# A change to a kernel

A Trainium2 kernel in raw Bass. Each change is traced through the code before it is run; then its result is given, and at the end why.

## The inputs

From the reference program:

~~~python
D_MODEL = 1024
BATCH = 1
SEQ = 512
DEPTH = 2
CHUNK = 64
Q_BLOCK = 128
EPS = 1e-6
SSD_HEAD_DIM = 64
SSD_WIDTH = D_MODEL // 2
SSD_HEADS = SSD_WIDTH // SSD_HEAD_DIM
SSD_GROUPS = 2
SSD_STATE = 64
CONV_WIDTH = 4
XBC_WIDTH = SSD_WIDTH + 2 * SSD_GROUPS * SSD_STATE
POOL_WINDOWS = (2, 4, 8, 16)
POOL_GROUPS = len(POOL_WINDOWS)
POOL_WIDTH = D_MODEL // 4
POOL_GROUP_DIM = POOL_WIDTH // POOL_GROUPS
SB_HEAD_DIM = 64
SB_WIDTH = D_MODEL // 4
SB_HEADS = SB_WIDTH // SB_HEAD_DIM
MIX_WIDTH = SSD_WIDTH + POOL_WIDTH + SB_WIDTH
IN_WIDTH = SSD_WIDTH + XBC_WIDTH + SSD_HEADS + POOL_WIDTH + 3 * SB_WIDTH
PEER_HEADS = 8
PEER_TOPK = 16
N_KEYS = 128
N_EXPERTS = N_KEYS * N_KEYS
PEER_QDIM = 256
PEER_HALF = PEER_QDIM // 2
PEER_BLOCK = 128
kernel_name = "hybrid_ssd_pool_stickbreak_peer"
_drawn_inputs = setup_inputs
def setup_inputs(seed: int = 0):
    key = jax.random.key(seed)
    ks = jax.random.split(key, 22)
    L, D = DEPTH, D_MODEL
    f32 = jnp.float32
    nrm = jax.random.normal
    dt0 = jnp.exp(jax.random.uniform(ks[9], (L, SSD_HEADS), f32,
                                     float(np.log(1e-3)), float(np.log(1e-1))))
    return {
        'x': nrm(ks[0], (BATCH, SEQ, D), f32),
        'c': nrm(ks[1], (BATCH, D), f32),
        'ada_w': nrm(ks[2], (L, D, 6 * D), f32) * (0.5 * D ** -0.5),
        'ada_b': nrm(ks[3], (L, 6 * D), f32) * 0.01,
        'mix_norm_g': 1.0 + 0.05 * nrm(ks[4], (L, D), f32),
        'ffn_norm_g': 1.0 + 0.05 * nrm(ks[5], (L, D), f32),
        'w_in': nrm(ks[6], (L, D, IN_WIDTH), f32) * D ** -0.5,
        'conv_w': nrm(ks[7], (L, CONV_WIDTH, XBC_WIDTH), f32) * CONV_WIDTH ** -0.5,
        'conv_b': nrm(ks[8], (L, XBC_WIDTH), f32) * 0.01,
        'dt_bias': dt0 + jnp.log(-jnp.expm1(-dt0)),
        'a_log': jnp.log(jax.random.uniform(ks[10], (L, SSD_HEADS), f32, 1.0, 16.0)),
        'd_skip': 1.0 + 0.05 * nrm(ks[11], (L, SSD_HEADS), f32),
        'ssd_norm_g': 1.0 + 0.05 * nrm(ks[12], (L, SSD_WIDTH), f32),
        'pool_w': nrm(ks[13], (L, POOL_GROUPS, POOL_GROUP_DIM, POOL_GROUP_DIM), f32) * POOL_GROUP_DIM ** -0.5,
        'pool_scale': 1.0 + 0.1 * nrm(ks[14], (L, POOL_WIDTH), f32),
        'w_out': nrm(ks[15], (L, MIX_WIDTH, D), f32) * MIX_WIDTH ** -0.5,
        'peer_wq': nrm(ks[16], (L, D, PEER_HEADS * PEER_QDIM), f32) * D ** -0.5,
        'peer_keys': nrm(ks[17], (L, PEER_HEADS, 2, N_KEYS, PEER_HALF), f32) * PEER_HALF ** -0.5,
        'peer_u': nrm(ks[18], (L, N_EXPERTS, D), f32) * D ** -0.5,
        'peer_v': nrm(ks[19], (L, N_EXPERTS, D), f32),
        'final_norm_g': 1.0 + 0.05 * nrm(ks[20], (D,), f32),
    }
def setup_inputs(seed=0):
    import zlib
    import numpy as np
    out = dict(_drawn_inputs(seed))
    spreads = {}
    factors = {'conv_b': 3.489}
    for name, (base, spread) in spreads.items():
        noise = np.random.default_rng([zlib.crc32(name.encode()), seed]).standard_normal(out[name].shape)
        drawn = base * np.exp(spread * noise) if base else spread * noise
        out[name] = jnp.asarray(drawn.astype(out[name].dtype))
    for name, factor in factors.items():
        out[name] = (out[name] * factor).astype(out[name].dtype)
    return out
~~~

## The kernel

This version passes the check below. Parts that the changes do not touch are left out, as marked.

~~~python
from contextlib import ExitStack, contextmanager
import concourse.bass as bass
from concourse import mybir
F32 = mybir.dt.float32
F32R = mybir.dt.float32r
U32 = mybir.dt.uint32
ALU = mybir.AluOpType
ACT = mybir.ActivationFunctionType
AX = mybir.AxisListType
P = 128
LAYERS = 2
D = 1024
KT = D // P
T = 512
NT = T // P
EPS = 1e-6
HEADS = 8
HD = 64
SB_HEADS = 4
XS0, B0, C0, XP0, Z0, Q0, K0, V0 = 0, 4, 5, 6, 8, 12, 14, 16
N_IN = 18
DT_TILE = 8
LOOSE = XP0
N_OUT = KT
N_Q = 16
N_KEYS = 128
OUT0 = N_IN
WQ0 = OUT0 + N_OUT
U0 = WQ0 + N_Q
EV0 = U0 + N_KEYS
STREAM = EV0 + N_KEYS
TAKEN = EV0
assert EV0 % 2 == 0 and U0 % 2 == 0 and WQ0 % 2 == 0 and OUT0 % 2 == 0
PAD = 16
PJW = PAD + T
ADA_W = 6 * D * KT // N_KEYS
ADA_BLOCKS = 6 * D // ADA_W
ADA_ROWS = KT // 2
ADA_TERMS = ADA_BLOCKS * KT
assert ADA_BLOCKS == N_KEYS // 8 and ADA_TERMS == N_KEYS
SEGS = 16
PH = 8
TOPK = 16
HK = PH * TOPK
assert HK == P
GROUP = 4
GROUPS = N_KEYS // GROUP
GCHUNK = 64
GCHUNKS = T // GCHUNK
QUAD = 4
QUADS = T // QUAD
G_PICK = 3
G_GATE0 = NT * G_PICK
TILE_QUADS = 2
G_GATE = QUADS // (TILE_QUADS * GROUP)
G_REST0 = G_GATE0 + G_GATE
G_CHUNK = GCHUNK // (QUAD * TILE_QUADS * GROUP)
assert G_REST0 + 2 <= GROUPS
PARAMS = [("ada_b", 48), ("g_mix", KT), ("g_ffn", KT), ("conv_w", 24), ("conv_b", 6), ("ssd_g", 4),
          ("pool_scale", 2), ("d_skip", 4), ("dt_bias", HEADS), ("a_log", HEADS),
          ("w_dt", KT * HEADS), ("pool_w", 2 * P)]
PCOL = {}
_c = 0
for _n, _w in PARAMS:
    PCOL[_n] = (_c, _w)
    _c += _w
NPAR = _c
DVE_STEPS = 460
HI_PARTS = 2 * KT + 2
ACT_STEPS = 8
class Steps:
    def __init__(self, eng, sem, settled=None):
        self.eng, self.sem, self.settled, self.base, self.n = eng, sem, settled, 0, 0
    def settle(self):
        self.eng.sem_inc(self.settled, 1)
    def link(self, ins):
        ins.then_inc(self.sem, 1)
        self.n += 1
        self.eng.wait_ge(self.sem, self.base + self.n)
    @contextmanager
    def loop(self, i, times, per):
        base, n = self.base, self.n
        self.base, self.n = base + n + i * per, 0
        yield
        assert self.n == per, (self.n, per)
        self.base, self.n = base, n + times * per
def build(nc, xT, cT, final_g, adaw, wst, params, keysT, g_dram, a_dram, outT):
    ctx = ExitStack()
    with ctx:
        def sb(name, shape, dt=F32, where=ctx):
            return where.enter_context(nc.sbuf_tensor(name, shape, dt))
        def sem(name):
            return ctx.enter_context(nc.semaphore(name))
# ... lines 94 to 97 left out
        ones = sb("ones", [P, P])
# ... lines 99 to 104 left out
        mod = sb("mod", [P, 6, KT])
        gs = sb("gs", [P, 2, KT])
        hH = sb("hH", [P, KT, T], F32R)
        hL = sb("hL", [P, KT, T], F32R)
# ... lines 109 to 111 left out
        tiny = sb("tiny", [P, 16, 32])
        def pcol(name, n=None):
            a, w = PCOL[name]
            return par[:, a:a + w]
        mixer = ExitStack()
        pj = sb("pj", [P, N_IN, PJW], where=mixer)
        h32 = sb("h32", [P, KT, T], where=mixer)
        nrm = sb("nrm", [P, 4, T], where=mixer)
        W4 = [T - P * i for i in range(NT)]
        O4 = [sum(W4[:i]) for i in range(NT)]
        WA = sum(W4)
        scan = ExitStack()
        xbc = sb("xbc", [P, 6, T], where=scan)
        xdt = sb("xdt", [P, NT, T], where=scan)
        y_tok = sb("y_tok", [P, NT, T], where=scan)
# ... lines 127 to 143 left out
        pool_c = sb("pool_c", [P, 2, PJW], where=pools)
        pooled = sb("pooled", [P, 2, T], where=pools)
        pools.close()
        nlk = [sb(f"nlk{s}", [P, WA], where=mixer) for s in range(2)]
        arg = [sb(f"arg{s}", [P, WA], where=mixer) for s in range(2)]
        mixer.close()
        mixed = h32
        router = ExitStack()
# ... lines 152 to 191 left out
        ada_acc = sb("ada_acc", [P, 6 * D], where=late)
        late.close()
        bank = [ctx.enter_context(nc.psum_tensor(f"bank{i}", [P, T], F32)) for i in range(8)]
# ... lines 195 to 202 left out
        s_adam = sem("modulation_done")
# ... lines 204 to 216 left out
        s_rhs = sem("rhs_ready")
        s_dve = sem("dve_steps")
# ... lines 219 to 245 left out
        s_ygv = sem("y_gated")
        s_ysq = sem("y_squares_ready")
        s_yss = sem("y_square_sum_done")
        s_yvar = sem("y_variance_ready")
        s_ymix = sem("y_and_pool_mixed_ready")
        s_yroot = sem("y_root_ready")
# ... lines 252 to 255 left out
        s_vtv = sem("v_tokens_ready")
# ... lines 257 to 286 left out
        def _(sp):
# ... lines 288 to 290 left out
            def load_w(l, n, s):
                sp.dma_start(w_raw[:, s, :], wst[l, n]).then_inc(s_raw[s], 16)
            def next_w(l, n, s):
                sp.wait_ge(s_wh, l * STREAM + n + 1)
                sp.wait_ge(s_wl, l * STREAM + n + 1)
                load_w(l, n + 2, s)
            def store_act(l, p, s):
                sp.wait_ge(s_taken, l * TAKEN + p * 2 + (U0 + 4))
                sp.dma_start(a_dram[p], act_out[:, s, :, :]).then_inc(s_ast[s], 16)
            def load_group(l, g, h, s):
                for q in range(2):
                    sp.wait_ge(s_ast[q], (l * GROUPS + g + 2) * 16)
                sp.dma_start(act_in[s][:, :, :, :], a_dram[bass.ds(g * 2, 2)].rearrange("q p b t -> p q b t")
                             ).then_inc(s_ain[s], 16)
                sp.dma_start(gates[s][:, :, :, :],
                             g_dram[:, :, bass.ds(g * GROUP, GROUP), :].rearrange("c p b t -> p c b t")
                             ).then_inc(s_gin[s], 16)
            def load_ada(src, cb, half, slot):
                sp.dma_start(ada_buf[:, slot, :, :], adaw[src, cb * 2 + half]).then_inc(s_ada[slot], 16)
            for c in range(4):
# ... lines 311 to 315 left out
            with sp.Fori(0, LAYERS) as l:
# ... lines 317 to 323 left out
                with sp.Fori(0, N_OUT // 2) as i:
                    for s in range(2):
                        next_w(l, i * 2 + OUT0 + s, s)
                sp.wait_ge(s_rhs, l * 3 + 2)
                sp.dma_start(keys[:, :, :], keysT[l]).then_inc(s_keys, 16)
                with sp.Fori(0, N_Q // 2) as i:
                    for s in range(2):
                        next_w(l, i * 2 + WQ0 + s, s)
                def groups(first, times):
                    with sp.Fori(first, first + times) as g:
                        for s in range(2):
                            for j in range(2):
                                next_w(l, g * GROUP + (U0 + 2 + 2 * s + j), j)
                            store_act(l, g * 2 + s, s)
                next_w(l, U0, 0)
                next_w(l, U0 + 1, 1)
                groups(0, GROUPS - 2)
                for s in range(2):
                    sp.wait_ge(s_gst[s], (l * (GCHUNKS // 2) + GCHUNKS // 2) * 16)
                for s in range(2):
                    load_group(l, s, 0, s)
                    load_ada(l, 0, s, s)
                groups(GROUPS - 2, 1)
                for j in range(2):
                    next_w(l, (EV0 - 2) + j, j)
                store_act(l, N_KEYS // 2 - 2, 0)
# ... lines 350 to 364 left out
        def _(pool):
            pool.memset(ones[:, :], 1.0).then_inc(s_const, 1)
            pool.memset(ident[:, :], 0.0).then_inc(s_const, 1)
            pool.memset(tri_le[:, :], 1.0).then_inc(s_const, 1)
            pool.memset(tri_ge[:, :], 1.0).then_inc(s_const, 1)
            pool.memset(tri_lt[:, :], 1.0).then_inc(s_const, 1)
            pool.iota(iota[:, :], pattern=[[1, P]], base=0, channel_multiplier=0,
                      allow_small_or_imprecise_dtypes=True).then_inc(s_const, 1)
            pool.iota(inv_count[:, :, :], pattern=[[0, 2], [1, T]], base=1, channel_multiplier=0,
                      allow_small_or_imprecise_dtypes=True).then_inc(s_const, 1)
            pool.wait_ge(s_const, 7)
            pool.affine_select(out=ident[:, :], in_=ident[:, :], compare_op=ALU.not_equal, fill=1.0,
                               base=0, pattern=[[-1, P]], channel_multiplier=1).then_inc(s_const, 1)
            pool.affine_select(out=tri_le[:, :], in_=tri_le[:, :], compare_op=ALU.is_ge, fill=0.0,
                               base=0, pattern=[[1, P]], channel_multiplier=-1).then_inc(s_const, 1)
            pool.affine_select(out=tri_ge[:, :], in_=tri_ge[:, :], compare_op=ALU.is_ge, fill=0.0,
                               base=0, pattern=[[-1, P]], channel_multiplier=1).then_inc(s_const, 1)
            pool.affine_select(out=tri_lt[:, :], in_=tri_lt[:, :], compare_op=ALU.is_gt, fill=0.0,
                               base=0, pattern=[[1, P]], channel_multiplier=-1).then_inc(s_const, 1)
        @block.scalar
        def _(act):
            steps = Steps(act, s_act)
            def hi(l, half, s, n=None):
                act.wait_ge(s_raw[s], (l * (STREAM // 2) + half + 1) * 16)
                if n is not None:
                    act.wait_ge(s_tile, l * STREAM + n + 1)
                nc.scalar.activation(w_hi[s][:, :, :].rearrange("p a b -> p (a b)"), w_raw[:, s, :],
                                     ACT.Copy).then_inc(s_wh, 1)
            def norm_squares(k0, k1):
                nc.scalar.activation(h32[:, k0:k1, :], x[:, k0:k1, :], ACT.Square).then_inc(s_sq, 1)
            def root(sem_in, val, src, dst, sem_out):
                act.wait_ge(sem_in, val)
                nc.scalar.activation(dst, src, ACT.Sqrt).then_inc(sem_out, 1)
            def normed_hi(l, which):
                for k in range(KT):
                    act.wait_ge(s_nrm, l * 2 * KT + (which * KT + k + 1))
                    nc.scalar.activation(hH[:, k, :], h32[:, k, :], ACT.Identity,
                                         bias=mod[:, 3 * which, k:k + 1]).then_inc(s_hh, 1)
            act.wait_ge(s_in, 48)
            nc.scalar.activation(tiny[:, 0, 0:KT], cond[:, :], ACT.Silu).then_inc(s_cond, 1)
            with act.Fori(0, LAYERS) as l:
# ... lines 406 to 413 left out
                def in_tile(half, s, n, fn=ACT.Copy):
                    hi(l, half + 1, s, n)
                    nc.scalar.activation(pj[:, n, PAD:PJW], bank[s][:, :], fn).then_inc(s_taken, 1)
# ... lines 417 to 419 left out
                for n in range(LOOSE, N_IN):
                    in_tile(n // 2, n % 2, n, ACT.Silu if Z0 <= n < Z0 + 4 else ACT.Copy)
                    if LOOSE < n <= LOOSE + 6:
                        j = n - LOOSE - 1
                        act.wait_ge(s_conv, l * 6 + j + 1)
                        nc.scalar.activation(xbc[:, j, :], xbc[:, j, :], ACT.Silu).then_inc(s_xbc, 1)
                    if n == DT_TILE + 1:
                        act.wait_ge(s_dt1, l + 1)
                        nc.scalar.activation(tiny[:, 3, :], tiny[:, 2, :], ACT.Exp)
                        nc.scalar.activation(tiny[:, 4, 0:HEADS], pcol("a_log"), ACT.Exp).then_inc(s_dt2, 1)
                        act.wait_ge(s_dt3, l + 1)
                        nc.scalar.activation(tiny[:, 6, :], tiny[:, 5, :], ACT.Ln).then_inc(s_dt4, 1)
# ... lines 432 to 436 left out
                    for g in range(2):
                        act.wait_ge(s_seg, l * 8 + tt * 2 + g + 1)
                        nc.scalar.activation(seg[:, g, :], seg[:, g, :], ACT.Exp).then_inc(s_exp, 1)
                act.wait_ge(s_ygv, l * 4 + 4)
                nc.scalar.activation(y_tok[:, :, :], xbc[:, 0:4, :], ACT.Square).then_inc(s_ysq, 1)
                root(s_yvar, l * 2 + 1, nrm[:, 0, :], nrm[:, 1, :], s_yroot)
                root(s_yvar, l * 2 + 2, nrm[:, 0, :], nrm[:, 1, :], s_yroot)
                def att_logs(h):
                    act.wait_ge(s_zv, l * 4 + h + 1)
                    if h >= 1:
                        act.wait_ge(s_nlk, l * 4 + h)
                    steps.link(nc.scalar.activation(ez[:, :], zs[h % 2][:, :], ACT.Abs))
                    steps.link(nc.scalar.activation(ez[:, :], ez[:, :], ACT.Exp, scale=-1.0))
                    nc.scalar.activation(ez[:, :], ez[:, :], ACT.Ln, bias=ones[:, 0:1]).then_inc(s_lg, 1)
                att_logs(0)
                act.wait_ge(s_ymix, l + 1)
                nc.scalar.activation(hH[:, 0:6, :], mixed[:, 0:6, :], ACT.Copy).then_inc(s_hh, 1)
                att_logs(1)
                for h in range(SB_HEADS):
                    act.wait_ge(s_arg, l * 4 + h + 1)
                    nc.scalar.activation(arg[h % 2][:, :], arg[h % 2][:, :], ACT.Exp).then_inc(s_w, 1)
                    if h + 2 < SB_HEADS:
                        att_logs(h + 2)
                act.wait_ge(s_ayv, l * 4 + 4)
                nc.scalar.activation(hH[:, 6:8, :], mixed[:, 6:8, :], ACT.Copy).then_inc(s_hh, 1)
                for n in range(N_OUT):
                    hi(l, n // 2 + (OUT0 // 2 + 1), n % 2, OUT0 + n)
                    if n % 2 == 1:
                        act.wait_ge(s_rhs, l * 3 + 2)
                        if n >= 3:
                            act.wait_ge(s_taken, l * TAKEN + (OUT0 + n - 2 + 3))
                            norm_squares(n - 3, n - 1)
                act.wait_ge(s_taken, l * TAKEN + WQ0 + 2)
                norm_squares(N_OUT - 2, N_OUT)
                root(s_var, l * 2 + 2, nrm[:, 0, :], nrm[:, 1, :], s_root)
# ... lines 472 to 477 left out
                def u_block(g, j):
                    hi(l, g * (GROUP // 2) + (U0 // 2 + j // 2 + 1), j % 2, g * GROUP + (U0 + j))
                    if j % 2 == 0:
                        act.wait_ge(s_ast[j // 2], (l * GROUPS + g + 1) * 16)
                    nc.scalar.activation(act_out[:, j // 2, j % 2, :], bank[j % 2][:, :], ACT.Gelu).then_inc(s_taken, 1)
                with act.Fori(0, NT) as tt:
# ... lines 484 to 489 left out
                    nc.scalar.activation(idxT[:, :, bass.ds(tt * P, P)],
                                         bank[2][:, 0:3 * P].rearrange("p (a b) -> p a b", a=3),
                                         ACT.Copy).then_inc(s_idx, 1)
                def store_chunk(c2, s, first):
                    if not first:
                        act.wait_ge(s_gst[s], (l * (GCHUNKS // 2) + c2) * 16)
# ... lines 496 to 525 left out
        def _(pe):
            mm = nc.tensor.matmul
            steps = Steps(pe, None, s_pset)
            def project(l, n, s):
                pe.wait_ge(s_wh, l * STREAM + n + 1)
                pe.wait_ge(s_wl, l * STREAM + n + 1)
                pe.wait_ge(s_taken, l * TAKEN + n + 1)
                for k in range(KT):
                    for a, b in ((w_hi, hH), (w_hi, hL), (w_lo, hH)):
                        last = mm(bank[s][:, :], a[s][:, k, :], b[:, k, :],
                                  start=(k == 0 and a is w_hi and b is hH),
                                  stop=(k == KT - 1 and a is w_lo))
                last.then_inc(s_tile, 1)
            def norm_sum(first):
                for k in range(KT):
                    if k % 2 == 0:
                        pe.wait_ge(s_sq, first + k // 2 + 1)
                    last = mm(bank[2][:, :], ones[:, :], h32[:, k, :], start=(k == 0), stop=(k == KT - 1))
                last.then_inc(s_ssum, 1)
# ... lines 545 to 551 left out
            pe.wait_ge(s_const, 11)
            pe.wait_ge(s_cond, 1)
            with pe.Fori(0, LAYERS) as l:
                def modulation(first, last_col):
                    for c in range(first, last_col):
                        ins = mm(bank[3][:, c:c + 1], ada_acc[:, c * P:(c + 1) * P], ones[:, 0:1], start=True, stop=True)
                    ins.then_inc(s_adam, 1)
                pe.wait_ge(s_adat, (l + 1) * ADA_TERMS)
                pe.wait_ge(s_gate, l + 1)
                modulation(0, 24)
                norm_sum(l * KT)
                modulation(24, 48)
                pe.wait_ge(s_rhs, l * 3 + 1)
                steps.settle()
                with pe.Fori(0, DT_TILE // 2) as i:
                    for s in range(2):
                        project(l, i * 2 + s, s)
                pe.wait_ge(s_h32, l + 1)
                w_dt = pcol("w_dt").rearrange("p (k h) -> p k h", k=KT)
                for tt in range(NT):
                    for k in range(KT):
# ... lines 573 to 579 left out
                mm(bank[5][:, 0:32], tri_le[:, :], tiny[:, 7, :], start=True, stop=True)
                mm(bank[5][:, 32:64], ones[:, :], tiny[:, 7, :], start=True, stop=True).then_inc(s_acs, 1)
                pe.wait_ge(s_pool, l + 1)
                pw = pcol("pool_w").rearrange("p (j c) -> p j c", j=2)
# ... lines 584 to 613 left out
                def decay_rows(tt, g):
                    for h in range(4):
                        last = mm(bank[7 if g == 0 else 2][:, h * P:(h + 1) * P],
                                  dta[:, tt, 4 * g + h:4 * g + h + 1].broadcast_to([P, P]), tri_le[:, :],
                                  start=True, stop=True)
                    last.then_inc(s_r, 1)
# ... lines 620 to 658 left out
                def att_scores(h):
                    r = slice(64 * (h % 2), 64 * (h % 2) + 64)
                    if h >= 1:
                        pe.wait_ge(s_zv, l * 4 + h)
                    for i in range(NT):
                        b, o = zb[i]
                        last = mm(bank[b][:, o:o + W4[i]], pj[r, K0 + h // 2, PAD + i * P:PAD + (i + 1) * P],
                                  pj[r, Q0 + h // 2, PAD + i * P:PJW], start=True, stop=True)
                    last.then_inc(s_z, 1)
                def att_sums(h):
                    pe.wait_ge(s_nlk, l * 4 + h + 1)
                    if h >= 1:
                        pe.wait_ge(s_arg, l * 4 + h)
                    for i in range(NT):
                        b, o = cb[i]
                        for j in range(i, NT):
                            last = mm(bank[b][:, o + (j - i) * P:o + W4[i]], tri_ge[:, :] if j == i else ones[:, :],
                                      nlk[h % 2][:, O4[j]:O4[j] + W4[j]], start=(j == i), stop=(j == NT - 1))
                    last.then_inc(s_cum, 1)
                def att_out(h):
                    r = slice(64 * (h % 2), 64 * (h % 2) + 64)
                    pe.wait_ge(s_wm, l * 4 + h + 1)
                    if h >= 2:
                        pe.wait_ge(s_ayv, l * 4 + h - 1)
                    for i in range(NT):
                        last = mm(bank[h % 2][r, i * P:T], v_tok[:, i, h * HD:(h + 1) * HD],
                                  arg[h % 2][:, O4[i]:O4[i] + W4[i]], start=(i == 0), stop=(i == NT - 1))
                    last.then_inc(s_ay, 1)
                pe.wait_ge(s_ygv, l * 4 + 4)
                att_scores(0)
                pe.wait_ge(s_ysq, l + 1)
                for g in range(2):
                    for k in range(2):
                        last = mm(bank[6 + g][:, :], ones[:, :], y_tok[:, 2 * g + k, :], start=(k == 0), stop=(k == 1))
                    last.then_inc(s_yss, 1)
                att_scores(1)
                pe.wait_ge(s_ymix, l + 1)
                pe.wait_ge(s_vtv, l + 1)
                for h in range(SB_HEADS):
                    att_sums(h)
                    if h + 2 < SB_HEADS:
                        att_scores(h + 2)
                    if h >= 1:
                        att_out(h - 1)
                att_out(SB_HEADS - 1)
                pe.wait_ge(s_rhs, l * 3 + 2)
                steps.settle()
                with pe.Fori(0, N_OUT // 2) as i:
                    for s in range(2):
                        project(l, i * 2 + (OUT0 + s), s)
                norm_sum(l * KT + KT // 2)
                pe.wait_ge(s_rhs, l * 3 + 3)
                pe.wait_ge(s_keys, (l + 1) * 16)
                steps.settle()
                def scores(n, s):
                    pe.wait_ge(s_taken, l * TAKEN + n + (WQ0 + 3))
                    pe.wait_ge(s_scv, l * N_Q + n + 1)
                    for tt in range(NT):
                        last = mm(bank[2 + s][:, tt * P:(tt + 1) * P], qT[:, s, tt * P:(tt + 1) * P],
                                  keys[:, bass.ds(n, 1), :].rearrange("p a b -> p (a b)"),
                                  start=True, stop=True)
                    last.then_inc(s_sc, 1)
                project(l, WQ0, 0)
                with pe.Fori(0, N_Q // 2 - 1) as i:
                    for s in range(2):
                        project(l, i * 2 + (WQ0 + s + 1), 1 - s)
# ... lines 725 to 748 left out
                with pe.Fori(G_REST0, GROUPS) as g:
                    for j in range(GROUP):
                        project(l, g * GROUP + (U0 + j), j % 2)
                def v_block(b, j, first=False, final=False):
                    pe.wait_ge(s_wh, l * STREAM + b + (EV0 + 1))
                    pe.wait_ge(s_wl, l * STREAM + b + (EV0 + 1))
                    pe.wait_ge(s_coef, l * N_KEYS + b + 1)
                    for k in range(KT):
                        for w, c in ((w_hi, c_hi), (w_hi, c_lo), (w_lo, c_hi)):
                            last = mm(bank[k][:, :], w[j % 2][:, k, :], c[:, j, :],
                                      start=(first and w is w_hi and c is c_hi), stop=(final and w is w_lo))
                        if final and k < KT - 1:
                            last.then_inc(s_out, 1)
                    last.then_inc(s_tile, 1)
# ... lines 763 to 773 left out
        def _(dve):
            steps = Steps(dve, s_dve, s_dset)
            link = steps.link
            v = nc.vector
            def lo(l, half, s, n=None):
                if n is not None:
                    dve.wait_ge(s_tile, l * STREAM + n + 1)
                dve.wait_ge(s_wh, l * STREAM + half * 2 + (s + 1))
                v.tensor_tensor(w_lo[s][:, :, :].rearrange("p a b -> p (a b)"), w_raw[:, s, :],
                                w_hi[s][:, :, :].rearrange("p a b -> p (a b)").bitcast(F32),
                                ALU.subtract).then_inc(s_wl, 1)
            def inv_root(psum, count, sem_var, sem_root, root_val):
                v.tensor_scalar(nrm[:, 0, :], psum, 1.0 / count, EPS, ALU.mult, ALU.add).then_inc(sem_var, 1)
                dve.wait_ge(sem_root, root_val)
                link(v.reciprocal(nrm[:, 2, :], nrm[:, 1, :]))
                link(v.tensor_tensor(nrm[:, 3, :], nrm[:, 2, :], nrm[:, 2, :], ALU.mult))
                link(v.tensor_tensor(nrm[:, 3, :], nrm[:, 3, :], nrm[:, 0, :], ALU.mult))
                link(v.tensor_scalar(nrm[:, 3, :], nrm[:, 3, :], -0.5, 1.5, ALU.mult, ALU.add))
                link(v.tensor_tensor(nrm[:, 2, :], nrm[:, 2, :], nrm[:, 3, :], ALU.mult))
            def normed(l, which):
                dve.wait_ge(s_ssum, l * 2 + which + 1)
                inv_root(bank[2][:, :], D, s_var, s_root, l * 2 + which + 1)
            def modulated(l, which):
                for k in range(KT):
                    v.scalar_tensor_tensor(h32[:, k, :], x[:, k, :], gs[:, which, k:k + 1], nrm[:, 2, :],
                                           ALU.mult, ALU.mult).then_inc(s_nrm, 1)
                for k in range(KT):
                    dve.wait_ge(s_hh, l * HI_PARTS + (which * (KT + 2) + k + 1))
                    ins = v.scalar_tensor_tensor(hL[:, k, :], h32[:, k, :], mod[:, 3 * which, k:k + 1],
                                                 hH[:, k, :].bitcast(F32), ALU.add, ALU.subtract)
                ins.then_inc(s_rhs, 1)
            dve.wait_ge(s_const, 11)
            for j, p0, w in ((0, 0, 2), (0, 64, 4), (1, 0, 8), (1, 64, 16)):
                ins = v.tensor_scalar(inv_count[p0:p0 + 64, j, :], inv_count[p0:p0 + 64, j, :], float(w), None, ALU.min)
# ... lines 808 to 813 left out
            def ada_term(done, chunks_in, cb, k, slot):
                q = k % ADA_ROWS
                if q == 0:
                    dve.wait_ge(s_ada[slot], chunks_in)
                acc = ada_acc[:, bass.ds(cb * ADA_W, ADA_W)]
                w, c = ada_buf[:, slot, q, :], tiny[:, 0, k:k + 1]
                if k == 0:
                    ins = v.tensor_scalar(acc, w, c, None, ALU.mult)
                else:
                    dve.wait_ge(s_adat, done)
                    ins = v.scalar_tensor_tensor(acc, w, c, acc, ALU.mult, ALU.add)
                ins.then_inc(s_adat, 1)
# ... lines 826 to 830 left out
            with dve.Fori(0, LAYERS) as l:
# ... lines 832 to 834 left out
                dve.wait_ge(s_par, (l + 1) * 16)
                v.memset(pj[:, :, 0:PAD], 0.0)
                normed(l, 0)
                dve.wait_ge(s_adam, l * 2 + 2)
                link(v.tensor_tensor(mod[:, :, :].rearrange("p a b -> p (a b)"), bank[3][:, 0:48], pcol("ada_b"), ALU.add))
                for w, name in ((0, "g_mix"), (1, "g_ffn")):
                    ins = v.scalar_tensor_tensor(gs[:, w, :], mod[:, 3 * w + 1, :], 1.0, pcol(name), ALU.add, ALU.mult)
                link(ins)
                modulated(l, 0)
                dve.wait_ge(s_rhs, l * 3 + 1)
                for k in range(KT):
                    ins = v.tensor_scalar(h32[:, k, :], h32[:, k, :], mod[:, 0, k:k + 1], None, ALU.add)
                ins.then_inc(s_h32, 1)
                q = lambda n: tiny[:, n, :]
                def in_lo(half, s, n):
                    lo(l, half + 1, s, n)
                def conv(j):
                    dve.wait_ge(s_taken, l * TAKEN + (XS0 + j + 3))
                    src = lambda w: pj[:, XS0 + j, PAD - 3 + w:PJW - 3 + w]
                    link(v.tensor_scalar(xbc[:, j, :], src(0), cw[:, j, 0:1], pcol("conv_b")[:, j:j + 1],
                                         ALU.mult, ALU.add))
                    for w in (1, 2):
                        link(v.scalar_tensor_tensor(xbc[:, j, :], src(w), cw[:, j, w:w + 1], xbc[:, j, :],
                                                    ALU.mult, ALU.add))
                    v.scalar_tensor_tensor(xbc[:, j, :], src(3), cw[:, j, 3:4], xbc[:, j, :],
                                           ALU.mult, ALU.add).then_inc(s_conv, 1)
                def time_step():
                    dve.wait_ge(s_dtm, l + 1)
                    bias = pcol("dt_bias").unsqueeze(1).broadcast_to([P, NT, HEADS])
                    link(v.tensor_tensor(q(1).rearrange("p (t h) -> p t h", t=NT),
                                         bank[4][:, 0:32].rearrange("p (t h) -> p t h", t=NT), bias, ALU.add))
                    v.scalar_tensor_tensor(q(2), q(1), -1.0, q(1), ALU.mult, ALU.min).then_inc(s_dt1, 1)
                    dve.wait_ge(s_dt2, l + 1)
                    v.tensor_scalar(q(5), q(3), 1.0, None, ALU.add).then_inc(s_dt3, 1)
                    dve.wait_ge(s_dt4, l + 1)
                    link(v.tensor_scalar(q(14), q(5), -1.0, None, ALU.add))
                    link(v.tensor_scalar(q(15), q(14), 0.0, None, ALU.is_equal))
                    link(v.tensor_tensor(q(14), q(14), q(15), ALU.add))
                    link(v.tensor_tensor(q(15), q(6), q(15), ALU.add))
                    link(v.reciprocal(q(14), q(14)))
                    link(v.tensor_tensor(q(15), q(15), q(14), ALU.mult))
                    link(v.tensor_tensor(q(15), q(15), q(3), ALU.mult))
                    link(v.scalar_tensor_tensor(q(1), q(1), 0.0, q(15), ALU.max, ALU.add))
                    ea = tiny[:, 4, 0:HEADS].unsqueeze(1).broadcast_to([P, NT, HEADS])
                    v.scalar_tensor_tensor(q(7).rearrange("p (t h) -> p t h", t=NT),
                                           q(1).rearrange("p (t h) -> p t h", t=NT), -1.0, ea,
                                           ALU.mult, ALU.mult).then_inc(s_dta, 1)
# ... lines 882 to 886 left out
                for n in range(LOOSE, N_IN):
                    in_lo(n // 2, n % 2, n)
                    if n < LOOSE + 6:
                        conv(n - LOOSE)
                    if n == DT_TILE:
                        time_step()
                    if n == LOOSE + 6:
                        dve.wait_ge(s_taken, l * TAKEN + (XP0 + 1 + 3))
                        link(v.tensor_tensor(pool_a[:, :, 1:], xp[:, :, 1:], xp[:, :, :PJW - 1], ALU.add))
# ... lines 896 to 905 left out
                    if n == LOOSE + 9:
                        v.tensor_tensor(pooled[:, :, :], pooled[:, :, :], xp[:, :, PAD:], ALU.subtract).then_inc(s_pool, 1)
                dve.wait_ge(s_acs, l + 1)
                link(v.tensor_copy(q(8), bank[5][:, 0:32]))
                v.tensor_copy(q(12), bank[5][:, 32:64])
                v.tensor_tensor(q(10), bank[5][:, 32:64], q(8), ALU.subtract).then_inc(s_acv, 1)
                dve.wait_ge(s_pm, l + 1)
                for j in range(2):
                    ins = v.tensor_scalar(mixed[:, 4 + j, :], bank[6 + j][:, :], pcol("pool_scale")[:, j:j + 1], None, ALU.mult)
                ins.then_inc(s_pmv, 1)
                def by_head(n, tt):
                    return tiny[:, n, tt * HEADS:(tt + 1) * HEADS].unsqueeze(2).broadcast_to([P, HEADS, HD])
                def heads(ap):
                    return ap.rearrange("p (h c) -> p h c", c=HD)
# ... lines 920 to 926 left out
                for j in range(2):
                    ins = v.tensor_copy(v_tok[:, :, j * P:(j + 1) * P], bank[j][:, :].rearrange("p (t c) -> p t c", t=NT))
                ins.then_inc(s_vtv, 1)
                for g in range(2):
                    dve.wait_ge(s_cb, l * 2 + g + 1)
# ... lines 932 to 936 left out
                for tt in range(NT):
# ... lines 938 to 971 left out
                    if tt == 0:
                        v.tensor_copy(y_tok[:, tt, :], bank[3][:, :]).then_inc(s_yv, 1)
                    else:
                        for g in range(2):
                            ins = v.tensor_tensor(heads(y_tok[:, tt, g * 256:(g + 1) * 256]), heads(bank[4 + 2 * g][:, 0:256]),
                                                  by_head(9, tt)[:, 4 * g:4 * g + 4, :], ALU.mult)
                        link(ins)
                        v.tensor_tensor(y_tok[:, tt, :], y_tok[:, tt, :], bank[3][:, :], ALU.add).then_inc(s_yv, 1)
                dve.wait_ge(s_taken, l * TAKEN + N_IN + 2)
                for j in range(4):
                    dve.wait_ge(s_yt, l * 4 + j + 1)
                    link(v.scalar_tensor_tensor(xbc[:, j, :], xbc[:, j, :], pcol("d_skip")[:, j:j + 1],
                                                bank[2 + j][:, :], ALU.mult, ALU.add))
                    v.tensor_tensor(xbc[:, j, :], xbc[:, j, :], pj[:, Z0 + j, PAD:PJW], ALU.mult).then_inc(s_ygv, 1)
                def att_scaled(h):
                    dve.wait_ge(s_z, l * 4 + h + 1)
                    for b, n, o in ((2, 512, 0), (3, 384, 512), (4, 384, 896)):
                        ins = v.tensor_scalar(zs[h % 2][:, o:o + n], bank[b][:, 0:n], HD ** -0.5, None, ALU.mult)
                    ins.then_inc(s_zv, 1)
                def att_keep(h):
                    dve.wait_ge(s_lg, l * 4 + h + 1)
                    lk = nlk[h % 2]
                    link(v.scalar_tensor_tensor(lk[:, :], zs[h % 2][:, :], 0.0, ez[:, :], ALU.max, ALU.add))
                    for i in range(NT):
                        ins = v.tensor_tensor(lk[:, O4[i]:O4[i] + P], lk[:, O4[i]:O4[i] + P], tri_lt[:, :], ALU.mult)
                    ins.then_inc(s_nlk, 1)
                def att_taken(h):
                    r = slice(64 * (h % 2), 64 * (h % 2) + 64)
                    dve.wait_ge(s_ay, l * 4 + h + 1)
                    v.tensor_copy(mixed[r, 6 + h // 2, :], bank[h % 2][r, :]).then_inc(s_ayv, 1)
                att_scaled(0)
                for g in range(2):
                    dve.wait_ge(s_yss, l * 2 + g + 1)
                    inv_root(bank[6 + g][:, :], 2 * P, s_yvar, s_yroot, l * 2 + g + 1)
                    for j in (2 * g, 2 * g + 1):
                        ins = v.scalar_tensor_tensor(mixed[:, j, :], xbc[:, j, :], pcol("ssd_g")[:, j:j + 1],
                                                     nrm[:, 2, :], ALU.mult, ALU.mult)
                    if g == 0:
                        link(ins)
                    else:
                        ins.then_inc(s_ymix, 1)
                att_scaled(1)
                dve.wait_ge(s_ymix, l + 1)
                att_keep(0)
                att_keep(1)
                for h in range(SB_HEADS):
                    w = arg[h % 2]
# ... lines 1019 to 1040 left out
                v.tensor_tensor(hL[:, 6:8, :], mixed[:, 6:8, :], hH[:, 6:8, :].bitcast(F32),
                                ALU.subtract).then_inc(s_rhs, 1)
                with dve.Fori(0, N_OUT // 2) as i:
                    for s in range(2):
# ... lines 1045 to 1047 left out
                        v.scalar_tensor_tensor(xk, bank[s][:, :], mod[:, 2, bass.ds(k, 1)], xk,
                                               ALU.mult, ALU.add).then_inc(s_taken, 1)
                normed(l, 1)
                modulated(l, 1)
# ... lines 1052 to 1078 left out
                def u_lo(g, j):
                    lo(l, g * (GROUP // 2) + (U0 // 2 + j // 2 + 1), j % 2, g * GROUP + (U0 + j))
                with dve.Fori(0, NT) as tt:
                    with steps.loop(tt, NT, 16):
                        def u_next(m):
                            u_lo(tt * G_PICK + m // GROUP, m % GROUP)
# ... lines 1085 to 1143 left out
                def coefs(h, s, j):
                    if j == 0:
                        dve.wait_ge(s_gin[s], (l * (GROUPS // 2) + h + 1) * 16)
                        dve.wait_ge(s_ain[s], (l * (GROUPS // 2) + h + 1) * 16)
                    link(v.tensor_tensor(coef[:, j % 2, :].rearrange("p (c t) -> p c t", c=GCHUNKS),
                                         act_in[s][:, j // 2, j % 2, :].rearrange("p (c t) -> p c t", c=GCHUNKS),
                                         gates[s][:, :, j, :], ALU.mult))
                    link(v.tensor_copy(c_hi[:, j, :], coef[:, j % 2, :]))
                    v.tensor_tensor(c_lo[:, j, :], coef[:, j % 2, :], c_hi[:, j, :].bitcast(F32),
                                    ALU.subtract).then_inc(s_coef, 1)
# ... lines 1154 to 1190 left out
def kernel(**inputs):
# ... lines 1192 to 1195 left out
    L = LAYERS
    def cols(v, n=KT):
        return v.reshape(L, n, P).transpose(0, 2, 1)
    def tiles(w):
        return w.reshape(L, KT, P, -1, P).transpose(0, 3, 2, 1, 4)
# ... lines 1201 to 1234 left out
    aps = [nc.dram_tensor(k, v.shape, F32, kind="ExternalInput").ap() for k, v in arrays.items()]
    g_dram = nc.dram_tensor("gate_matrices", (GCHUNKS, P, N_KEYS, GCHUNK), F32).ap()
    a_dram = nc.dram_tensor("activations", (N_KEYS // 2, P, 2, T), F32).ap()
    out = nc.dram_tensor("outT", (P, KT, T), F32, kind="ExternalOutput").ap()
# ... lines 1239 to 1243 left out
~~~

## The check

Each version is built for the chip and then run in the instruction-level simulator with its race detector on. The run must end, and the outputs must be finite and agree with the reference within bounds. A version can fail by a data race, a semaphore race, a deadlock, NaN or inf, wrong values, a read of memory that it has not written, or a refusal by the build. The simulator fills memory that was never written with NaN and refuses most reads of bytes that still belong to an earlier tile. The race detector takes semaphore waits and drains, with what follows from them, as order. Queue order serves between TensorE's matmuls and transposes, except in the row-tile case below; on another engine it does not order a compute instruction's write after an earlier compute instruction's read, whatever the distance. It also counts as data races, when nothing orders them, two engines on one PSUM bank and 32-partition quadrant, reads included; two matmuls from different row tiles of one tiling mode into one bank and quadrant; and two Pool instructions in which different Q7 cores both read or both write the same 16 partitions, the cores being counted from each operand's start partition. A wait on an engine's compute instruction covers its earlier compute instructions. Most reads of SBUF or PSUM bytes last written under another tensor's name are refused, padding included.

## Change 1, to the kernel above

~~~diff
--- before.py
+++ after.py
@@ -65,7 +65,8 @@
     PCOL[_n] = (_c, _w)
     _c += _w
 NPAR = _c
-DVE_STEPS = 460
+DVE_STEPS = 462
+RHS_PARTS = 2 * KT + 1
 HI_PARTS = 2 * KT + 2
 ACT_STEPS = 8
 class Steps:
@@ -144,8 +145,9 @@
         pool_c = sb("pool_c", [P, 2, PJW], where=pools)
         pooled = sb("pooled", [P, 2, T], where=pools)
         pools.close()
+        arg = [sb(f"arg{s}", [P, WA], where=mixer) for s in range(2)]
+        sb("to_xdt", [P, 6 * T - 2 * WA], where=mixer)
         nlk = [sb(f"nlk{s}", [P, WA], where=mixer) for s in range(2)]
-        arg = [sb(f"arg{s}", [P, WA], where=mixer) for s in range(2)]
         mixer.close()
         mixed = h32
         router = ExitStack()
@@ -324,7 +326,7 @@
                 with sp.Fori(0, N_OUT // 2) as i:
                     for s in range(2):
                         next_w(l, i * 2 + OUT0 + s, s)
-                sp.wait_ge(s_rhs, l * 3 + 2)
+                sp.wait_ge(s_rhs, l * RHS_PARTS + KT + 1)
                 sp.dma_start(keys[:, :, :], keysT[l]).then_inc(s_keys, 16)
                 with sp.Fori(0, N_Q // 2) as i:
                     for s in range(2):
@@ -337,13 +339,15 @@
                             store_act(l, g * 2 + s, s)
                 next_w(l, U0, 0)
                 next_w(l, U0 + 1, 1)
-                groups(0, GROUPS - 2)
+                groups(0, G_REST0 + 1)
                 for s in range(2):
                     sp.wait_ge(s_gst[s], (l * (GCHUNKS // 2) + GCHUNKS // 2) * 16)
-                for s in range(2):
-                    load_group(l, s, 0, s)
-                    load_ada(l, 0, s, s)
-                groups(GROUPS - 2, 1)
+                load_group(l, 0, 0, 0)
+                groups(G_REST0 + 1, 1)
+                load_ada(l, 0, 0, 0)
+                load_group(l, 1, 0, 1)
+                groups(G_REST0 + 2, GROUPS - 1 - (G_REST0 + 2))
+                load_ada(l, 0, 1, 1)
                 for j in range(2):
                     next_w(l, (EV0 - 2) + j, j)
                 store_act(l, N_KEYS // 2 - 2, 0)
@@ -437,10 +441,6 @@
                     for g in range(2):
                         act.wait_ge(s_seg, l * 8 + tt * 2 + g + 1)
                         nc.scalar.activation(seg[:, g, :], seg[:, g, :], ACT.Exp).then_inc(s_exp, 1)
-                act.wait_ge(s_ygv, l * 4 + 4)
-                nc.scalar.activation(y_tok[:, :, :], xbc[:, 0:4, :], ACT.Square).then_inc(s_ysq, 1)
-                root(s_yvar, l * 2 + 1, nrm[:, 0, :], nrm[:, 1, :], s_yroot)
-                root(s_yvar, l * 2 + 2, nrm[:, 0, :], nrm[:, 1, :], s_yroot)
                 def att_logs(h):
                     act.wait_ge(s_zv, l * 4 + h + 1)
                     if h >= 1:
@@ -448,10 +448,14 @@
                     steps.link(nc.scalar.activation(ez[:, :], zs[h % 2][:, :], ACT.Abs))
                     steps.link(nc.scalar.activation(ez[:, :], ez[:, :], ACT.Exp, scale=-1.0))
                     nc.scalar.activation(ez[:, :], ez[:, :], ACT.Ln, bias=ones[:, 0:1]).then_inc(s_lg, 1)
+                act.wait_ge(s_ygv, l * 4 + 4)
+                nc.scalar.activation(y_tok[:, :, :], xbc[:, 0:4, :], ACT.Square).then_inc(s_ysq, 1)
                 att_logs(0)
+                root(s_yvar, l * 2 + 1, nrm[:, 0, :], nrm[:, 1, :], s_yroot)
+                att_logs(1)
+                root(s_yvar, l * 2 + 2, nrm[:, 0, :], nrm[:, 1, :], s_yroot)
                 act.wait_ge(s_ymix, l + 1)
                 nc.scalar.activation(hH[:, 0:6, :], mixed[:, 0:6, :], ACT.Copy).then_inc(s_hh, 1)
-                att_logs(1)
                 for h in range(SB_HEADS):
                     act.wait_ge(s_arg, l * 4 + h + 1)
                     nc.scalar.activation(arg[h % 2][:, :], arg[h % 2][:, :], ACT.Exp).then_inc(s_w, 1)
@@ -462,7 +466,7 @@
                 for n in range(N_OUT):
                     hi(l, n // 2 + (OUT0 // 2 + 1), n % 2, OUT0 + n)
                     if n % 2 == 1:
-                        act.wait_ge(s_rhs, l * 3 + 2)
+                        act.wait_ge(s_rhs, l * RHS_PARTS + KT + 1)
                         if n >= 3:
                             act.wait_ge(s_taken, l * TAKEN + (OUT0 + n - 2 + 3))
                             norm_squares(n - 3, n - 1)
@@ -526,11 +530,13 @@
         def _(pe):
             mm = nc.tensor.matmul
             steps = Steps(pe, None, s_pset)
-            def project(l, n, s):
+            def project(l, n, s, rhs=None):
                 pe.wait_ge(s_wh, l * STREAM + n + 1)
                 pe.wait_ge(s_wl, l * STREAM + n + 1)
                 pe.wait_ge(s_taken, l * TAKEN + n + 1)
                 for k in range(KT):
+                    if rhs is not None:
+                        pe.wait_ge(s_rhs, rhs + k + 1)
                     for a, b in ((w_hi, hH), (w_hi, hL), (w_lo, hH)):
                         last = mm(bank[s][:, :], a[s][:, k, :], b[:, k, :],
                                   start=(k == 0 and a is w_hi and b is hH),
@@ -552,20 +558,21 @@
             pe.wait_ge(s_const, 11)
             pe.wait_ge(s_cond, 1)
             with pe.Fori(0, LAYERS) as l:
-                def modulation(first, last_col):
+                def modulation(b, first, last_col):
                     for c in range(first, last_col):
-                        ins = mm(bank[3][:, c:c + 1], ada_acc[:, c * P:(c + 1) * P], ones[:, 0:1], start=True, stop=True)
+                        ins = mm(bank[b][:, c:c + 1], ada_acc[:, c * P:(c + 1) * P], ones[:, 0:1], start=True, stop=True)
                     ins.then_inc(s_adam, 1)
                 pe.wait_ge(s_adat, (l + 1) * ADA_TERMS)
                 pe.wait_ge(s_gate, l + 1)
-                modulation(0, 24)
+                modulation(3, 0, 2 * KT)
                 norm_sum(l * KT)
-                modulation(24, 48)
-                pe.wait_ge(s_rhs, l * 3 + 1)
-                steps.settle()
-                with pe.Fori(0, DT_TILE // 2) as i:
+                modulation(5, 2 * KT, 4 * KT)
+                project(l, 0, 0, rhs=l * RHS_PARTS)
+                project(l, 1, 1)
+                with pe.Fori(1, DT_TILE // 2) as i:
                     for s in range(2):
                         project(l, i * 2 + s, s)
+                modulation(5, 4 * KT, 6 * KT)
                 pe.wait_ge(s_h32, l + 1)
                 w_dt = pcol("w_dt").rearrange("p (k h) -> p k h", k=KT)
                 for tt in range(NT):
@@ -678,6 +685,8 @@
                 def att_out(h):
                     r = slice(64 * (h % 2), 64 * (h % 2) + 64)
                     pe.wait_ge(s_wm, l * 4 + h + 1)
+                    if h == 0:
+                        pe.wait_ge(s_ymix, l + 1)
                     if h >= 2:
                         pe.wait_ge(s_ayv, l * 4 + h - 1)
                     for i in range(NT):
@@ -687,13 +696,12 @@
                 pe.wait_ge(s_ygv, l * 4 + 4)
                 att_scores(0)
                 pe.wait_ge(s_ysq, l + 1)
+                pe.wait_ge(s_vtv, l + 1)
                 for g in range(2):
                     for k in range(2):
-                        last = mm(bank[6 + g][:, :], ones[:, :], y_tok[:, 2 * g + k, :], start=(k == 0), stop=(k == 1))
+                        last = mm(bank[g][:, :], ones[:, :], y_tok[:, 2 * g + k, :], start=(k == 0), stop=(k == 1))
                     last.then_inc(s_yss, 1)
                 att_scores(1)
-                pe.wait_ge(s_ymix, l + 1)
-                pe.wait_ge(s_vtv, l + 1)
                 for h in range(SB_HEADS):
                     att_sums(h)
                     if h + 2 < SB_HEADS:
@@ -701,15 +709,13 @@
                     if h >= 1:
                         att_out(h - 1)
                 att_out(SB_HEADS - 1)
-                pe.wait_ge(s_rhs, l * 3 + 2)
+                pe.wait_ge(s_rhs, l * RHS_PARTS + KT + 1)
                 steps.settle()
                 with pe.Fori(0, N_OUT // 2) as i:
                     for s in range(2):
                         project(l, i * 2 + (OUT0 + s), s)
                 norm_sum(l * KT + KT // 2)
-                pe.wait_ge(s_rhs, l * 3 + 3)
                 pe.wait_ge(s_keys, (l + 1) * 16)
-                steps.settle()
                 def scores(n, s):
                     pe.wait_ge(s_taken, l * TAKEN + n + (WQ0 + 3))
                     pe.wait_ge(s_scv, l * N_Q + n + 1)
@@ -718,7 +724,7 @@
                                   keys[:, bass.ds(n, 1), :].rearrange("p a b -> p (a b)"),
                                   start=True, stop=True)
                     last.then_inc(s_sc, 1)
-                project(l, WQ0, 0)
+                project(l, WQ0, 0, rhs=l * RHS_PARTS + KT + 1)
                 with pe.Fori(0, N_Q // 2 - 1) as i:
                     for s in range(2):
                         project(l, i * 2 + (WQ0 + s + 1), 1 - s)
@@ -799,9 +805,8 @@
                                            ALU.mult, ALU.mult).then_inc(s_nrm, 1)
                 for k in range(KT):
                     dve.wait_ge(s_hh, l * HI_PARTS + (which * (KT + 2) + k + 1))
-                    ins = v.scalar_tensor_tensor(hL[:, k, :], h32[:, k, :], mod[:, 3 * which, k:k + 1],
-                                                 hH[:, k, :].bitcast(F32), ALU.add, ALU.subtract)
-                ins.then_inc(s_rhs, 1)
+                    v.scalar_tensor_tensor(hL[:, k, :], h32[:, k, :], mod[:, 3 * which, k:k + 1],
+                                           hH[:, k, :].bitcast(F32), ALU.add, ALU.subtract).then_inc(s_rhs, 1)
             dve.wait_ge(s_const, 11)
             for j, p0, w in ((0, 0, 2), (0, 64, 4), (1, 0, 8), (1, 64, 16)):
                 ins = v.tensor_scalar(inv_count[p0:p0 + 64, j, :], inv_count[p0:p0 + 64, j, :], float(w), None, ALU.min)
@@ -835,13 +840,12 @@
                 dve.wait_ge(s_par, (l + 1) * 16)
                 v.memset(pj[:, :, 0:PAD], 0.0)
                 normed(l, 0)
-                dve.wait_ge(s_adam, l * 2 + 2)
-                link(v.tensor_tensor(mod[:, :, :].rearrange("p a b -> p (a b)"), bank[3][:, 0:48], pcol("ada_b"), ALU.add))
-                for w, name in ((0, "g_mix"), (1, "g_ffn")):
-                    ins = v.scalar_tensor_tensor(gs[:, w, :], mod[:, 3 * w + 1, :], 1.0, pcol(name), ALU.add, ALU.mult)
-                link(ins)
+                dve.wait_ge(s_adam, l * 3 + 1)
+                m1 = mod[:, 0:2, :].rearrange("p a b -> p (a b)")
+                link(v.tensor_tensor(m1, bank[3][:, 0:2 * KT], pcol("ada_b")[:, 0:2 * KT], ALU.add))
+                link(v.scalar_tensor_tensor(gs[:, 0, :], mod[:, 1, :], 1.0, pcol("g_mix"), ALU.add, ALU.mult))
                 modulated(l, 0)
-                dve.wait_ge(s_rhs, l * 3 + 1)
+                dve.wait_ge(s_rhs, l * RHS_PARTS + KT)
                 for k in range(KT):
                     ins = v.tensor_scalar(h32[:, k, :], h32[:, k, :], mod[:, 0, k:k + 1], None, ALU.add)
                 ins.then_inc(s_h32, 1)
@@ -889,6 +893,10 @@
                     if n < LOOSE + 6:
                         conv(n - LOOSE)
                     if n == DT_TILE:
+                        dve.wait_ge(s_adam, l * 3 + 3)
+                        m2 = mod[:, 2:6, :].rearrange("p a b -> p (a b)")
+                        link(v.tensor_tensor(m2, bank[5][:, 2 * KT:6 * KT], pcol("ada_b")[:, 2 * KT:6 * KT], ALU.add))
+                        link(v.scalar_tensor_tensor(gs[:, 1, :], mod[:, 4, :], 1.0, pcol("g_ffn"), ALU.add, ALU.mult))
                         time_step()
                     if n == LOOSE + 6:
                         dve.wait_ge(s_taken, l * TAKEN + (XP0 + 1 + 3))
@@ -1002,17 +1010,17 @@
                 att_scaled(0)
                 for g in range(2):
                     dve.wait_ge(s_yss, l * 2 + g + 1)
-                    inv_root(bank[6 + g][:, :], 2 * P, s_yvar, s_yroot, l * 2 + g + 1)
+                    inv_root(bank[g][:, :], 2 * P, s_yvar, s_yroot, l * 2 + g + 1)
                     for j in (2 * g, 2 * g + 1):
                         ins = v.scalar_tensor_tensor(mixed[:, j, :], xbc[:, j, :], pcol("ssd_g")[:, j:j + 1],
                                                      nrm[:, 2, :], ALU.mult, ALU.mult)
                     if g == 0:
                         link(ins)
+                        att_keep(0)
+                        att_scaled(1)
                     else:
                         ins.then_inc(s_ymix, 1)
-                att_scaled(1)
                 dve.wait_ge(s_ymix, l + 1)
-                att_keep(0)
                 att_keep(1)
                 for h in range(SB_HEADS):
                     w = arg[h % 2]
~~~

### Trace

1. Hunks in order.
- `DVE_STEPS` 460→462; new `RHS_PARTS` = 17.
- `arg` allocated first, then padding `to_xdt`, then `nlk`.
- SP: `s_rhs` threshold rescaled; `load_group`/`load_ada` moved earlier among `groups`.
- ACT: order becomes Square, `att_logs(0)`, root 1, `att_logs(1)`, root 2; `s_rhs` rescaled.
- PE: `project` gains per-k `s_rhs` waits; `modulation` in three parts (bank 3, 5, 5); two `steps.settle()` removed; y square sums move to banks 0/1; `s_ymix` wait moves into `att_out(0)`.
- DVE: `s_rhs` per k; `mod` split in two; `inv_root` reads banks 0/1; `att_keep(0)`, `att_scaled(1)` move between g=0 and g=1.

2. `s_rhs` per layer: 8 (`modulated(l,0)`) + 1 (`hL[:, 6:8]`) + 8 = 17. Thresholds for l=0: 1..8, 9, 10..17; for l=1: 18..25, 26, 27..34. Every printed wait lands on its intended increment. `s_adam` gives 3 per layer; waits are 1, 3 then 4, 6. Links: two before, four after, so +2 matches 462.

3. Removed settles. `settle` increments `s_pset`. Whether anything waits on `s_pset` lies in omitted lines. The `s_rhs` increments waited for come from one engine, DVE, in program order.

4. Bank 5. PE writes columns 16:32, then 32:48 after the projections 0..7. DVE reads 16:48 behind `s_adam >= l*3+3`, with `link`. The later `mm(bank[5][:, 0:32], tri_le, tiny[:, 7, :])` reads `q(7)`, produced by `time_step()` after that link, so its wait covers the read. Does DVE's new wait block PE? Project 7 needs `s_wl >= 8`, given by DVE before n=8 of its loop. `modulation(5, 32, 48)` follows with no wait. `mod[:, 2:6]` and `gs[:, 1]` are first read at the out projection and at `modulated(l,1)`, both later on DVE. Earlier layer-end users of bank 5 sit behind `s_gate`/`s_adat`, ahead of all three parts.

5. SP groups. G_GATE0 = 12, QUADS = 128, G_GATE = 128/8 = 16, G_REST0 = 28, GROUPS = 32. Before: 0..29, loads, 30. After: 0..28, 29, then `groups(30, 1)`; the same coverage. `load_group(l, g)` reads `a_dram[2g:2g+2]` and waits `s_ast[q] >= (l*32+g+2)*16`, long met by g=28. `act_in`, `gates` and slot 0 of `ada_buf` are now written while U groups 29 and 30 run. Their placement and the `s_gst` producers are in omitted lines. The asserted `G_REST0 + 2 <= GROUPS` holds.

6. New layout, in floats per partition. W4 = 512, 384, 256, 128, so WA = 1280. After `scan` and `pools` close, allocation restarts at the address of `xbc`.
- `xbc` 0..3072, `xdt` 3072..5120, `y_tok` 5120..7168.
- Before: `nlk0` 0..1280, `nlk1` 1280..2560 (over `xbc`), `arg0` 2560..3840, `arg1` 3840..5120.
- After: `arg0` 0..1280, `arg1` 1280..2560, pad 512, `nlk0` 3072..4352, `nlk1` 4352..5632.
`nlk1` now overlaps `y_tok[:, 0, :]` (5120..5632). The mixer region grows by 512 floats, inside the scan region's extent.

7. `att_keep(0)` writes `nlk0` over `xdt`. Its last readers are the scan's matmuls. DVE has waited on `s_yt`, `s_z` and `s_yss` from later PE instructions, which covers them.

8. `att_keep(1)` writes `nlk1` over `y_tok[:, 0]`. PE read it in the g=0 sum; DVE has waited `s_yss >= l*2+2` before that point. ACT's Square write precedes through `s_ysq`. Ordered. In the next layer `xdt` and `y_tok` are rewritten under their own names before being read.

9. `arg` over `xbc[0:5]`. DVE's writes of `arg` come in the h loop, after `dve.wait_ge(s_ymix, l + 1)`, which covers its own reads of `xbc[:, 2:4]`. ACT's Square read of `xbc` is covered through `s_ysq`→`s_yss`. ACT's Exp on `arg` waits `s_arg`.

10. Deadlock trace, l=0.
- PE: scores(0) → `s_z`=1; sums → `s_yss`=1, 2; scores(1) waits `s_zv>=1`.
- DVE: scaled(0) → `s_zv`=1; variance g=0 → `s_yvar`=1; waits `s_yroot>=1`.
- ACT: Square, logs(0) → `s_lg`=1, root 1.
- DVE: mixes, keep(0) → `s_nlk`=1, scaled(1) (needs `s_z>=2`, available) → `s_zv`=2; variance g=1.
- ACT: logs(1) (needs `s_zv>=2`, `s_nlk>=1`), root 2.
- DVE: `s_ymix`=1, keep(1) with `s_lg`=2.
- PE: sums(0) needs `s_nlk>=1`; scores(2) needs `s_zv>=2`; sums(1) needs `s_nlk>=2` and `s_arg>=1`; out(0) needs `s_wm`, `s_ymix`.
No cycle forms. Layer 1 shifts by 4, 2 and 1 consistently.

11. `ez` and `nrm`. logs(1) rewrites `ez` after `s_nlk>=1`, the increment after keep(0)'s read. Root 2 rewrites `nrm[:, 1]` behind `s_yvar`=2, after the linked reciprocal. DVE's second write of `nrm[:, 0]` follows `s_yroot>=1` and its linked reads; `nrm[:, 2]` is rewritten after `link(ins)`.

12. Does `zs` conflict with scan data? scaled(0) keeps its position. scaled(1) now writes `zs[1]` before g=1's reads of `xbc[:, 2:4]`. The allocation of `zs` and `ez` is in omitted lines, so an overlap cannot be tested. In the old order scaled(1) followed the `s_ymix` instruction without a wait on it, which the detector would have flagged had `zs[1]` overlapped `xbc[:, 2:4]`.

13. Banks 0/1 for the y sums. Earlier readers: DVE's `v_tok` copies, covered by the moved `pe.wait_ge(s_vtv, l + 1)`; ACT's `in_tile` copies, covered through DVE's `s_taken` wait before `s_ygv`. Later writer: `att_out(0)` to bank 0 waits `s_ymix`, and `att_out(1)` to bank 1 follows it, after DVE's variance reads. Other scan reads of banks 0/1 by DVE precede the `s_ygv` increment.

14. `att_sums(0)` without `s_ymix`. It writes the `cb` banks while DVE may be reading bank 1 in `inv_root` g=1 and banks 2–4 in `att_scaled(1)`. Scores occupy 2, 3, 4 and outputs 0, 1. The old `s_ymix` wait guarded banks 6/7, which points to `cb` using 5–7; its definition is omitted. Earlier DVE reads of 5–7 precede the `s_nlk` increment that sums(0) waits on.

15. Early projection. `project(l, 0, 0, rhs)` reads `hH[:, k]` and `hL[:, k]` after `s_rhs >= k+1`; that DVE instruction waited on `s_hh` for k, so `hH` is covered. ACT and DVE write only later k slices meanwhile. Bank 0's earlier readers are covered by `pe.wait_ge(s_gate, l + 1)`. At WQ0, `normed_hi` overwrites `hH` after the out projections, through `s_ssum`→`s_nrm`. Project 1 follows k=7's wait.

16. Weighing. No printed line gives a fault certain or possible on some schedule. The riskiest visible new access is `nlk1` written over `y_tok[:, 0]`, closed by `dve.wait_ge(s_yss, l * 2 + g + 1)` at g=1; next is the bank 0 reuse, closed by `pe.wait_ge(s_ymix, l + 1)` in `att_out`. Residual risk lies in the earlier SP loads, the `cb` banks and the removed settles, all tied to omitted lines. The version is expected to pass.

Verdict before the run: it passes the check (chance of passing: 62 in 100).

### Result

The version passed the check.

## Why change 1 passed

A near version failed with a data race:

~~~text
PsumBankConflict: PSUM bank conflict (core 0): DVE READ(bank3) and the earlier PE WRITE(bank3) both use PSUM bank 3, partitions 0-31, and nothing orders them: the earlier instruction is PE instruction #40 and engine DVE is only synchronized with PE instructions through #24.
Prior Instruction I-2579 :  PE Matmult out=[dt.float32@bank3_set+31:[[512, 128], [1, 1]]] in=[dt.float32@ones_set:[[128, 128], [1, 1]], dt.float32@ada_acc_set+3968:[[6144, 128], [1, 128]]] start_tensor_calc=True stop_tensor_calc=True tile_size=(128, 128) tile_position=(0, 0)  update:S[modulation_done]++1
[cut]
~~~

From that version to this one:

~~~diff
--- before.py
+++ after.py
@@ -559,13 +559,13 @@
             pe.wait_ge(s_cond, 1)
             with pe.Fori(0, LAYERS) as l:
-                def modulation(first, last_col):
+                def modulation(b, first, last_col):
                     for c in range(first, last_col):
-                        ins = mm(bank[3][:, c:c + 1], ada_acc[:, c * P:(c + 1) * P], ones[:, 0:1], start=True, stop=True)
+                        ins = mm(bank[b][:, c:c + 1], ada_acc[:, c * P:(c + 1) * P], ones[:, 0:1], start=True, stop=True)
                     ins.then_inc(s_adam, 1)
                 pe.wait_ge(s_adat, (l + 1) * ADA_TERMS)
                 pe.wait_ge(s_gate, l + 1)
-                modulation(0, 2 * KT)
+                modulation(3, 0, 2 * KT)
                 norm_sum(l * KT)
-                modulation(2 * KT, 4 * KT)
+                modulation(5, 2 * KT, 4 * KT)
                 project(l, 0, 0, rhs=l * RHS_PARTS)
                 project(l, 1, 1)
@@ -573,5 +573,5 @@
                     for s in range(2):
                         project(l, i * 2 + s, s)
-                modulation(4 * KT, 6 * KT)
+                modulation(5, 4 * KT, 6 * KT)
                 pe.wait_ge(s_h32, l + 1)
                 w_dt = pcol("w_dt").rearrange("p (k h) -> p k h", k=KT)
@@ -896,5 +896,5 @@
                         dve.wait_ge(s_adam, l * 3 + 3)
                         m2 = mod[:, 2:6, :].rearrange("p a b -> p (a b)")
-                        link(v.tensor_tensor(m2, bank[3][:, 2 * KT:6 * KT], pcol("ada_b")[:, 2 * KT:6 * KT], ALU.add))
+                        link(v.tensor_tensor(m2, bank[5][:, 2 * KT:6 * KT], pcol("ada_b")[:, 2 * KT:6 * KT], ALU.add))
                         link(v.scalar_tensor_tensor(gs[:, 1, :], mod[:, 4, :], 1.0, pcol("g_ffn"), ALU.add, ALU.mult))
                         time_step()
~~~

The most fragile place is the split modulation. DVE now reads the first part early, behind `dve.wait_ge(s_adam, l * 3 + 1)`, which covers only `modulation(3, 0, 2 * KT)`. PE goes on to the second part after `norm_sum` with no wait on that read.

In the near version the second part wrote bank 3, columns 16:32. The message names its last matmul, I-2579 (`bank3_set+31`, `ada_acc_set+3968` = 31 × 128). DVE was synchronized only through PE #24, the 16 matmuls of the first part plus the 8 of `norm_sum`, while the write is #40. The message is cut before it prints the DVE read, but the only printed DVE read of bank 3 at that point, after the `s_ssum` wait in `normed(l, 0)` that reaches #24, is `bank[3][:, 0:2 * KT]`.

The rule is in the check: two engines on one bank and quadrant are a data race when nothing orders them; and in the Trainium skill, "PSUM — Partial Sum Buffer": two engines on one bank and quadrant at the same time collide even at disjoint columns. On trn2 that raises `PSUM_COLLISION` and mostly corrupts the read (not run for this kernel).

`modulation(5, 2 * KT, 4 * KT)` and `modulation(5, 4 * KT, 6 * KT)` move the later parts to bank 5, which DVE reads only after `s_adam >= l * 3 + 3`. The original kernel used bank 3 throughout and waited for `l * 2 + 2`, all 48 columns, before reading.

The trace in hindsight. The forecast was right. Step 4 cleared bank 5, but no step asked whether PE still writes bank 3 while DVE reads it after the first `s_adam` count, the risk the near version exposes; step 16 ranked `nlk1` riskiest instead.

Two steps are false in a detail, and neither affects the verdict. Step 1 says the SP loads moved earlier: only `load_group(l, 0, 0, 0)` did, from after group 29 to after group 28; `load_ada(l, 0, 0, 0)` and `load_group(l, 1, 0, 1)` still follow group 29, and `load_ada(l, 0, 1, 1)` moved later, after group 30. Step 4 puts the first reads of `mod[:, 2:6]` at the out projection and `modulated(l, 1)`, on DVE: `mod[:, 4, :]` is read by the very next instruction, behind the `link`, and ACT's `normed_hi` reads `mod[:, 3]` for `which` = 1 behind `s_nrm`.

Steps 3, 5, 12 and 14 rested on left-out lines. Step 6 inferred that the allocator restarts at `xbc`, and step 4 assumed what `s_gate` covers. Step 14 guessed `cb` uses banks 5–7. The pass settles, for the simulator, that the moved SP loads, the `cb` banks and the removed `steps.settle()` calls raise no race or deadlock.

To carry over. When a block of matmuls into one PSUM bank is split so that another engine reads the first part early, check whether TensorE writes that same bank again, at any columns, before the read is known complete. The later parts need another bank or quadrant, or a wait on the read.
